# A change to a kernel

A Trainium2 kernel in Tile for eight cores. Each change is traced through the code before it is run; then its result is given, and at the end why.

## The inputs

From the reference program:

~~~python
D_MODEL = 1024
BATCH = 1
SEQ = 1024
DEPTH = 1
CHUNK = 64
Q_BLOCK = 128
HEAD_DIM_RWKV = 64
RWKV_DIM = D_MODEL // 2
RWKV_HEADS = RWKV_DIM // HEAD_DIM_RWKV
DECAY_LORA = 64
ICLR_LORA = 64
GATE_LORA = 160
GN_EPS = 64e-5
MLA_HEADS = D_MODEL // 128
Q_LORA = 384
KV_LORA = 256
QK_NOPE = 64
QK_ROPE = 32
V_HEAD = 64
QK_HEAD = QK_NOPE + QK_ROPE
ROPE_THETA = 10000.0
D_FF = 2752
LN_EPS = 1e-5
RMS_EPS = 1e-6
ALPHA = (2.0 * DEPTH) ** 0.25
BETA = (8.0 * DEPTH) ** -0.25
SHIFT_COLS = 3 * RWKV_DIM + DECAY_LORA + ICLR_LORA + GATE_LORA
MLA_COLS = Q_LORA + KV_LORA + QK_ROPE
IN_COLS = SHIFT_COLS + MLA_COLS + 2 * D_MODEL
kernel_name = "hybrid_rwkv7_mla_macaron_deepnorm"
_first_inputs = setup_float32
~~~

The reference program's inputs, by name, type and shape, before any split over the cores:

~~~text
x: bfloat16 [1, 1024, 1024]
ffn1_w1: bfloat16 [1, 1024, 2752]
ffn1_w3: bfloat16 [1, 1024, 2752]
ffn1_w2: bfloat16 [1, 2752, 1024]
ln1_g: bfloat16 [1, 1024]
ln1_b: bfloat16 [1, 1024]
w_in: bfloat16 [1, 1024, 4544]
mu_shift: bfloat16 [1, 1824]
w0: bfloat16 [1, 512]
w_decay_up: bfloat16 [1, 64, 512]
a0: bfloat16 [1, 512]
w_iclr_up: bfloat16 [1, 64, 512]
w_gate_up: bfloat16 [1, 160, 512]
k_k: bfloat16 [1, 512]
k_a: bfloat16 [1, 512]
r_k: bfloat16 [1, 8, 64]
gn_g: bfloat16 [1, 512]
gn_b: bfloat16 [1, 512]
q_norm_g: bfloat16 [1, 384]
w_q_up: bfloat16 [1, 384, 768]
kv_norm_g: bfloat16 [1, 256]
w_kv_up: bfloat16 [1, 256, 1024]
w_up_rwkv: bfloat16 [1, 512, 1024]
w_up_mla: bfloat16 [1, 512, 1024]
w_o: bfloat16 [1, 1024, 1024]
ln2_g: bfloat16 [1, 1024]
ln2_b: bfloat16 [1, 1024]
ffn2_w1: bfloat16 [1, 1024, 2752]
ffn2_w3: bfloat16 [1, 1024, 2752]
ffn2_w2: bfloat16 [1, 2752, 1024]
ln3_g: bfloat16 [1, 1024]
ln3_b: bfloat16 [1, 1024]
~~~

## The kernel

This version passes the check below. Parts that the changes do not touch are left out, as marked.

~~~python
import numpy as np
import ml_dtypes
import concourse.bass as bass
from concourse import mybir
from concourse.replica_groups import get_hbm_peer
from concourse.libnrt import PhysicalAddress, logical_to_physical_core_id, get_dma_mask_from_physical
BF = mybir.dt.bfloat16
F32 = mybir.dt.float32
AF = mybir.ActivationFunctionType
OP = mybir.AluOpType
AX = mybir.AxisListType
POOL = mybir.EngineType.Pool
# ... lines 13 to 30 left out
def _consts():
# ... lines 32 to 36 left out
    def put(name, a):
        a = np.asarray(a, np.float32)
        cols[name] = (sum(p.shape[1] for p in parts), a.shape[1])
        parts.append(a)
# ... lines 41 to 46 left out
    put("zero", np.zeros((n, n)))
# ... lines 48 to 72 left out
def kernel(tc, ins, outs):
    nc = tc.nc
    V, S, T, P = nc.vector, nc.scalar, nc.tensor, nc.gpsimd
# ... lines 76 to 84 left out
    with (
        tc.sbuf_pool(name="sb", bufs=1) as sb,
        tc.sbuf_pool(name="wp", bufs=WBUFS) as wp,
        tc.sbuf_pool(name="wk", bufs=2) as wk,
        tc.psum_pool(name="ps", bufs=4) as pp,
    ):
# ... lines 91 to 98 left out
        def dma(out, in_):
# ... lines 100 to 103 left out
            if gate[1]:
                if len(loads) >= gate[1]:
                    after(d, loads[-gate[1]], mybir.DependencyClass.Sync)
                loads.append(d)
# ... lines 108 to 113 left out
        def psum(dt=F32, n=512):
            return pp.tile([128, n], dt, name="psA", tag="a", bufs=3)
        def psm(dt=F32, n=512):
            return pp.tile([128, n], dt, name="psM", tag="m", bufs=2)
        def pst_(dt=F32, n=512):
            return pp.tile([128, n], dt, name="psT", tag="t", bufs=2)
        def psg(dt=F32, n=512):
            return pp.tile([128, n], dt, name="psG", tag="g", bufs=1)
        def flat(t):
            return t[:].rearrange("p j t -> p (j t)")
# ... lines 124 to 127 left out
        S.dma_start(out=ident_t[:], in_=id_d[:, :])
        nc.sync.dma_start(out=xp[:], in_=I["x"][bass.ds(128 - par_ * 128, 128), :])
        ident = ident_t[:]
# ... lines 131 to 133 left out
        for c in range(2):
# ... lines 135 to 137 left out
            f1.append((a, b, 256))
        for c0, c1 in ((512, 1024), (1024, FH)):
            f1.append((chunk(w1[:, :, c0:c1], 8, c1 - c0), chunk(w3[:, :, c0:c1], 8, c1 - c0), c1 - c0))
        cst = sb.tile([128, cst_np.shape[1]], BF, name="cst")
        nc.sync.dma_start(out=cst[:], in_=cst_d[:, :])
        def C(name):
            a, w = ccol[name]
            return cst[:, a:a + w]
# ... lines 146 to 148 left out
        P.dma_start(out=prow[0:14, :], in_=mu[0:1792].rearrange("(r f) -> r f", f=128))
        P.dma_start(out=prow[14:15, 0:32], in_=mu[1792:1824].rearrange("(r f) -> r f", r=1))
# ... lines 151 to 162 left out
        P.dma_start(out=ind4[:], in_=ind_d[:, :])
        P.dma_start(out=brow[:, 0, :], in_=I["w0"].rearrange("(r f) -> r f", r=4))
        P.dma_start(out=brow[:, 1, :], in_=I["a0"].rearrange("(r f) -> r f", r=4))
        ctab = sb.tile([128, 40], F32, name="ctab")
        P.dma_start(out=ctab[:], in_=core_d[bass.ds(pid_p, 1), :, :].rearrange("o p f -> (o p) f"))
        w2c = []
        for c in range(2):
            w2c.append(chunk(I["ffn1_w2"][c * 512:(c + 1) * 512, :].rearrange("(j p) d -> p j d", p=128), 4, D))
# ... lines 171 to 173 left out
        w2c.append(t[:].rearrange("p (k f) -> p k f", k=4))
# ... lines 175 to 182 left out
        wA = chunk(win[:, :, MLA0:MLA0 + 512], 8, 512)
        s2 = slot()
        wB = load(s2, 0, win[:, :, MLA0 + 512:MLA0 + 672], 8, 160)
        wqu = load(s2, 1280, I["w_q_up"].rearrange("(k p) f -> p k f", p=128), 3, 768)
        wrkv = {}
        wrkv["k"] = chunk(win[:, :, 512:1024], 8, 512)
        def rsqrt(out, in_, w, eps):
            t = wk.tile([128, 8], F32, name="rs_t")
            V.tensor_scalar(t[:, 0:w], in_, 1.0, eps, OP.mult, OP.add)
            P.tensor_tensor(out, t[:, 0:w], nh1[:].to_broadcast([128, w]), OP.pow)
        epsg = sb.tile([128, 1], F32, name="epsg")
# ... lines 194 to 199 stand in the diff
            st = wk.tile([128, 2, 6], F32, name="ln_st")
            for c in range(2):
                fill(c, slice(c * 512, (c + 1) * 512))
                V.bn_stats(st[:, c, :], u[:, c * 512:(c + 1) * 512])
            ag = wk.tile([128, 2], F32, name="ln_ag")
            V.bn_aggr(ag[:], st[:].rearrange("p a b -> p (a b)"))
            rs = wk.tile([128, 1], F32, name="ln_rs")
            rsqrt(rs[:], ag[:, 1:2], 1, eps)
            sls = [slice(c * 256, (c + 1) * 256) for c in range(4)]
            for c in (0, 3, 1, 2):
                V.scalar_tensor_tensor(u[:, sls[c]], u[:, sls[c]], ag[:, 0:1], lnp[n + "g"][:, sls[c]], OP.subtract, OP.mult)
            for c in (0, 3, 1, 2):
                if c == 3:
                    S.activation(u[:, sls[c]], u[:, sls[c]], AF.Identity, scale=rs[:])
                    P.tensor_tensor(out[:, sls[c]], u[:, sls[c]], lnp[n + "b"][:, sls[c]], OP.add)
                else:
                    V.scalar_tensor_tensor(out[:, sls[c]], u[:, sls[c]], rs[:], lnp[n + "b"][:, sls[c]], OP.mult, OP.add)
# ... lines 217 to 219 left out
        for i, src in enumerate((xo, xp)):
            pt = pst_(BF, 1024)
            for k in range(8):
                T.transpose(pt[:, k * 128:(k + 1) * 128], src[:, k * 128:(k + 1) * 128], ident)
            (V.tensor_copy if i == 0 else S.copy)(xT[:, :, i * 128:(i + 1) * 128], pt[:].rearrange("p (k t) -> p k t", k=8))
        hT = sb.tile([128, 11, 256], BF, name="ffn1_hT", tag="t7")
        j0 = 0
        for a, b, nco in f1:
            for c0 in range(0, nco, 256):
                nw = min(256, nco - c0)
                pa, pb = pst_(), psum()
# ... lines 231 to 237 left out
                si = wk.tile([128, 512], F32, name="ffn_si", tag="si", bufs=3)
                S.activation(si[0:m, 0:n * 256], pa[0:m, 0:n * 256], AF.Silu)
                V.tensor_tensor(hT[0:m, j0:j0 + n, :].rearrange("p j t -> p (j t)"), si[0:m, 0:n * 256],
                                pb[0:m, 0:n * 256], OP.mult)
                j0 += n
        def ffn1_out(t0, last=True):
            po = [psm(), psm()] if last else [psum(), psum()]
# ... lines 245 to 252 left out
        S.copy(pbf[:, 0:512], pq[0][:])
# ... lines 254 to 263 left out
        pst = psum(BF, 1024)
        T.transpose(pst[:, 0:64], prow[:], ident[0:64, 0:64])
# ... lines 266 to 270 left out
        V.tensor_scalar(omu[:], prm[:, 0:15], -1.0, 1.0, OP.mult, OP.add)
# ... lines 272 to 274 left out
        V.tensor_scalar(der[:, 4:8], prm[:, ka0:ka0 + 4], -0.5, 1.0, OP.mult, OP.add)
        rmask = sb.tile([128, 4, 128], BF, name="rmask", tag="tk")
        P.memset(rmask[:], 1.0)
        P.memset(rmask[:, :, 0:1], 0.0)
        for h in range(2):
            T.matmul(po[h][:], lhsT=ident, rhs=prx[:, h * 512:(h + 1) * 512], start=False, stop=True)
        u = sb.tile([128, D], F32, name="u")
        u_first = []
        def fill1(c, sl):
            u_first.append(V.scalar_tensor_tensor(u[:, sl], po[c][:], 0.5 / ALPHA, xo[:, sl], OP.mult, OP.add))
        h1 = sb.tile([128, D], F32, name="h1")
# ... lines 286 to 291 stand in the diff
        layer_norm(u, "ln1", 1e-5 / ALPHA ** 2, h1, fill1, tail)
        gate[0] = u_first[0]
        s1 = slot()
        wC = load(s1, 0, win[:, :, 1536:1824], 8, 288)
        wdec, wicl = s1[:, 2304:2816], s1[:, 2816:3328]
        dma(wdec[0:64, :], I["w_decay_up"])
        dma(wicl[64:128, :], I["w_iclr_up"])
        P.memset(wdec[64:128, :], 0.0)
        P.memset(wicl[0:64, :], 0.0)
        wrkv["v"] = chunk(win[:, :, 1024:1536], 8, 512)
        for c in (0, 3, 1, 2):
            sl = slice(c * 256, (c + 1) * 256)
            (P if c == 3 else V).tensor_tensor(h1l[:, sl], h1[:, sl], h1b[:, sl], OP.subtract)
        pth = [psm(BF, 512), psm(BF, 512)]
        ptl = pst_(BF, 1024)
# ... lines 307 to 319 stand in the diff
            cc.remote_dma_broadcast_einops(halos[:], halo[:], remote_sem=recv, repeat="R p f -> S p R f")
            cc.wait_inc(recv, 16, acquire=[halos[:]])
        hsel = sb.tile([128, 8, 8], F32, name="hsel")
        V.tensor_tensor(hsel[:], halos[:], ctab[:, 32:40].unsqueeze(2).to_broadcast([128, 8, 8]), OP.mult)
        hs1 = sb.tile([128, 8], F32, name="hs1")
        V.tensor_reduce(hs1[:], hsel[:].rearrange("p r k -> p k r"), AX.X, OP.add)
        have_halo = V.tensor_copy(hT1[:, :, 0], hs1[:])
        gate[:] = [have_halo, 1]
        wrkv["r"] = chunk(win[:, :, 0:512], 8, 512)
        s3 = slot()
        wkvu = load(s3, 0, I["w_kv_up"].rearrange("(k p) f -> p k f", p=128), 2, D)
# ... lines 331 to 340 left out
        def proj(w, c0, m, dst):
            for k in range(8):
                T.matmul(dst, lhsT=w[:, k, c0:c0 + m], rhs=hT1[:, k, :], start=(k == 0), stop=(k == 7))
        def shift_a(src, m, mrow):
            t = wk.tile([128, 128], F32, name="sh_t", bufs=2)
            S.activation(t[0:m, :], src[:, 1:129], AF.Identity, scale=omu[0:m, mrow:mrow + 1])
            return t
        def shift(dst, src, m, mrow):
            t = shift_a(src, m, mrow)
            V.scalar_tensor_tensor(dst, src[:, 0:128], prm[0:m, mrow:mrow + 1], t[0:m, :], OP.mult, OP.add)
        def ft(name, dt=F32):
            if name in ("gT", "bg", "RB", "eN"):
                return sb.tile([128, 4, 128], dt, name=name)
            if dt is BF:
                return sb.tile([128, 4, 128], dt, name="b_" + name, tag="b1", bufs=11)
            return sb.tile([128, 4, 128], dt, name="f_" + name, tag="f2", bufs=4)
        def bc(name):
            r, n = prm_rows[name]
            return prm[:, r:r + n].unsqueeze(2).to_broadcast([128, n, 128])
        def proj2(n, jj):
            pr = psm()
            for j in range(2):
                proj(wrkv[n], (2 * jj + j) * 128, 128, pr[:, j * 129:(j + 1) * 129])
            return pr
        def shift2(t, pr, jj, row):
            ts = [shift_a(pr[:, j * 129:(j + 1) * 129], 128, row + 2 * jj + j) for j in range(2)]
            for j in range(2):
                V.scalar_tensor_tensor(t[:, 2 * jj + j, :], pr[:, j * 129:j * 129 + 128],
                                       prm[:, row + 2 * jj + j:row + 2 * jj + j + 1], ts[j][:], OP.mult, OP.add)
# ... lines 370 to 374 left out
        def drain(g):
            for _ in g:
                pass
        idb = ident.unsqueeze(1).to_broadcast([128, 4, 128])
# ... lines 379 to 385 left out
        Cz = sb.tile([128, 4, 2, 128], BF, name="Cz")
# ... lines 387 to 389 left out
        for z in (Cz, Rz):
# ... lines 391 to 393 left out
        with tc.manual_schedule(engines={E.PE, E.DVE, E.Activation, E.Pool}):
            latf = sb.tile([128, 5, 128], BF, name="lath", tag="g0")
            latl = sb.tile([128, 5, 128], BF, name="latl", tag="g1")
            lsq = sb.tile([128, 5, 128], BF, name="lsq", tag="g2")
            plA, plB = pst_(), pst_()
            pl = [plA[:, j * 128:(j + 1) * 128] for j in range(4)] + [plB[:, 0:128]]
            def lat(s, src, js):
                for j in js:
                    w, c = (wA, j * 128) if j < 4 else (wB, 0)
                    for k in range(8):
                        T.matmul(pl[j], lhsT=w[:, k, c:c + 128], rhs=src[:, k, :], start=False, stop=False, skip_group_check=True)
                if 4 in js:
# ... lines 406 to 412 stand in the diff
            pw, pa_ = psum(), psum()
            for p, b in ((pw, 0), (pa_, 1)):
                T.matmul(p[:], lhsT=brow[:, b, :], rhs=ind4[:], start=True, stop=False)
            pc = psum()
            proj(wC, 0, 128, pc[:, 0:129])
            shift(lo[:, 0, :], pc[:, 0:129], 128, 12)
            S.activation(lob[0:64, 0, :], lo[0:64, 0, :], AF.Tanh)
            V.tensor_copy(lob[64:128, 0, :], lo[64:128, 0, :])
            kf = ft("p_k", BF)
            pk0 = proj2("k", 0)
# ... lines 423 to 426 left out
            lw, ta = ft("lw"), ft("ta", BF)
            shift2(kf, pk0, 0, 4)
            S.activation(flat(lw), pw[:], AF.Tanh, scale=0.5)
            pk1 = proj2("k", 1)
            S.activation(flat(ta), pa_[:], AF.Tanh, scale=0.5)
            S.preload_act_table_set("natural_log_exp_and_others")
            V.tensor_scalar(flat(lw), flat(lw), 1.0, None, OP.add)
            Lc = ft("Lc")
            V.tensor_tensor_scan(flat(Lc), flat(rmask), flat(lw), 0.0, OP.mult, OP.add)
            shift2(kf, pk1, 1, 4)
            kk, ksq = ft("kk"), ft("ksq", BF)
            V.tensor_tensor(kk[:], kf[:], bc("k_k"), OP.mult)
            S.activation(eL[:, :, 1:129], Lc[:], AF.Exp, scale=-0.5 * EM05)
            eN = ft("eN")
            S.activation(eN[:], Lc[:], AF.Exp, scale=0.5 * EM05)
# ... lines 442 to 461 stand in the diff
            bh = ft("bh", BF)
            V.scalar_tensor_tensor(flat(bh), flat(kk), 0.5, flat(rn), OP.mult, OP.mult)
            fk, kh = ft("fk", BF), ft("kh", BF)
            V.scalar_tensor_tensor(flat(fk), flat(ta), -1.0, flat(kfh), OP.add, OP.mult)
            P.tensor_tensor(flat(fk), flat(fk), flat(kf), OP.add)
            P.tensor_tensor(flat(kh), flat(fk), flat(eN), OP.mult)
            ng0 = prm_rows["q_norm_g"][0]
            rms = sb.tile([128, 2], F32, name="rms")
            rst = sb.tile([128, 2], F32, name="rst")
            qpe = sb.tile([128, 9, 32], F32, name="qpe", tag="g3")
            def latf_out(j):
                S.activation(latf[:, j, :], pl[j], AF.Identity, scale=prm[:, ng0 + j:ng0 + j + 1])
            for j in range(4):
                latf_out(j)
            AA = sb.tile([128, 2, 8, 128], BF, name="AA", tag="u")
            ATc, ALc = AA[:, 0], AA[:, 1]
# ... lines 478 to 480 left out
            def heads(p, lh, z, g, swap=False):
                for i in range(4):
                    h = 4 * g + i
                    a, b = lh[:, h // 2, :], z[:, h // 2, h % 2, :]
                    T.matmul(p[:, i * 128:(i + 1) * 128], lhsT=b if swap else a, rhs=a if swap else b, start=True, stop=True)
            def masked(dst, p, mask, g):
                V.tensor_tensor(dst[:, 4 * g:4 * g + 4, :], p[:].rearrange("p (h t) -> p h t", h=4),
                                C(mask).unsqueeze(1).to_broadcast([128, 4, 128]), OP.mult)
            def masked_slow(dst, p, mask, g):
                dv = dst[:, 4 * g:4 * g + 4, :]
                S.copy(dv, p[:].rearrange("p (h t) -> p h t", h=4))
                P.tensor_tensor(dv, dv, C(mask).unsqueeze(1).to_broadcast([128, 4, 128]), OP.mult)
            def unmasked(dst, p, g):
                S.copy(dst[:, 4 * g:4 * g + 4, :], p[:].rearrange("p (h t) -> p h t", h=4))
            lv = {}
            def level(l, g, eng, src):
                t = sb.tile([128, 4, 128], BF, name="lv%d_%d" % (l, g))
                eng.tensor_tensor(t[:], src, C("lv%d" % l).unsqueeze(1).to_broadcast([128, 4, 128]), OP.mult)
                lv[l, g] = t
            Dm, Dt, pt_ = [None, None], [None, None], []
            for g in range(2):
# ... lines 502 to 518 stand in the diff
            elb = eL[:, :, 128:129].to_broadcast([128, 4, 128])
            rf = ft("p_r", BF)
            for g in range(2):
# ... lines 522 to 527 stand in the diff
                p = psg(BF, 1024) if g == 0 else psum(BF, 1024)
# ... lines 529 to 535 stand in the diff
            ut = [wk.tile([128, 2, 256], BF, name="Y%d" % g, bufs=1) for g in range(2)]
            def product(g, l, mat, rhs, mask, odd, dst):
                p = psum()
                for i in range(4):
                    T.matmul(p[:, i * 64:(i + 1) * 64], lhsT=mat[:, 4 * g + i, :], rhs=half(rhs[g][:, i, :], l, odd),
                             start=True, stop=True)
                mk = half(C(mask), l, odd).unsqueeze(1).to_broadcast([128, 4, 64 >> l, 1 << l])
                V.tensor_tensor(dst[g][:, l % 2, :].rearrange("p (h n b) -> p h n b", h=4, b=1 << l),
                                p[:, 0:256].rearrange("p (h n b) -> p h n b", h=4, b=1 << l), mk, OP.mult)
            def grow(g, l, mat, d, z, odd):
                p = psum()
                T.matmul(p[:, 0:256], lhsT=ident, rhs=half(flat(d[g]), l, odd), start=True, stop=False)
# ... lines 548 to 550 left out
                S.copy(half(flat(d[g]), l, odd), p[:, 0:256].rearrange("p (n b) -> p n b", b=1 << l))
            def inverse():
                for l in range(1, 6):
                    if l < 5:
                        for g in range(2):
                            product(g, l, ATc, Dm, "lv%d" % l, 0, zt)
                    if l == 1:
                        unmasked(ALc, pals[0], 0)
                        p = psum()
                        heads(p, bh, Cz, 1, True)
                        unmasked(ALc, p, 1)
# ... lines 562 to 567 left out
                    yield
                    for g in range(2):
                        grow(g, l, Dm, Dt, ut, 1)
                    yield
            X = sb.tile([128, 8, 128], BF, name="X", tag="r2")
            tok = {}
            def token_major(n, src):
                ptt = psm(BF, 1024)
                for j in range(4):
                    T.transpose(ptt[:, j * 128:(j + 1) * 128], src[:, j, :], ident)
                t = sb.tile([128, 512], BF, name="tok_" + n, tag="tk" if n == "k" else "tok_" + n)
# ... lines 579 to 587 stand in the diff
                P.tensor_tensor(bT[:], bh[:], elb, OP.mult)
                yield
                pk_ = []
                for g in range(2):
                    p = psm()
                    heads(p, kh, Cz, g)
                    pk_.append(p)
                    yield
                    masked_slow(AKc, p, "masksu", g)
                    if g == 0:
                        P.tensor_tensor(kT[:], kh[:], elb, OP.mult)
                out = token_major("v", vf)
# ... lines 600 to 605 left out
                for g in range(2):
                    p = psm()
                    for i in range(4):
                        h = 4 * g + i
                        j, par = h // 2, h % 2
                        T.matmul(p[:, i * 128:i * 128 + 64], lhsT=Cz[:, j, par, :], rhs=ident[:, par * 64:par * 64 + 64],
# ... lines 612 to 615 left out
                    S.activation(X[:, 4 * g:4 * g + 4].rearrange("p h f -> p (h f)"), p[:], AF.Copy, scale=-1.0)
                out = token_major("k", kT)
                for g in range(2):
                    level(6, g, P, ATc[:, 4 * g:4 * g + 4, :])
                yield
                out()
                for jj in range(2):
                    pr = proj2("r", jj)
                    yield
                    shift2(rf, pr, jj, 0)
                for par in range(2):
                    ps_ = slice(par * 64, par * 64 + 64)
# ... lines 628 to 635 stand in the diff
                            T.matmul(p[:, j * 128:(j + 1) * 128], lhsT=wG[q][:, k, j * 128:(j + 1) * 128], rhs=hi[:, k, :],
                                     start=(k == 0), stop=(k == 7))
                        yield
                    S.activation(tg[:, 4 * q:4 * q + 4, :].rearrange("p j t -> p (j t)"), p[:], AF.Tanh, scale=0.5)
                    yield
            RB, bg, gT = ft("RB", BF), ft("bg", BF), ft("gT", BF)
            def gate_side():
                pc2 = psg()
                proj(wC, 128, 128, pc2[:, 0:129])
                proj(wC, 256, 32, pc2[0:32, 129:258])
                yield
                t1_, t2_ = shift_a(pc2[:, 0:129], 128, 13), shift_a(pc2[0:32, 129:258], 32, 14)
                V.scalar_tensor_tensor(lo[:, 1, :], pc2[:, 0:128], prm[:, 13:14], t1_[:], OP.mult, OP.add)
                V.scalar_tensor_tensor(lo[0:32, 2, :], pc2[0:32, 129:257], prm[0:32, 14:15], t2_[0:32, :], OP.mult, OP.add)
                yield
                S.activation(sg[:, 0, :], lo[:, 1, :], AF.Tanh, scale=0.5)
                S.activation(sg[0:32, 1, :], lo[0:32, 2, :], AF.Tanh, scale=0.5)
                P.tensor_scalar(lob[:, 1, :], sg[:, 0, :], 0.5, 0.5, OP.mult, OP.add)
                P.tensor_scalar(lob[0:32, 2, :], sg[0:32, 1, :], 0.5, 0.5, OP.mult, OP.add)
# ... lines 655 to 662 left out
                S.copy(flat(gT), pg[:])
                yield
            def bonus():
                rk, rk2 = ft("rk", BF), ft("rk2", BF)
                P.tensor_tensor(flat(rk), flat(rf), flat(fk), OP.mult)
                P.tensor_tensor(rk2[:], rk[:], bc("r_k"), OP.mult)
                yield
                yield
                pb_ = psg()
                T.matmul(pb_[:], lhsT=C("bones"), rhs=flat(rk2), start=True, stop=True)
                yield
                V.tensor_tensor(flat(bg), pb_[:], flat(vf), OP.mult)
                P.tensor_tensor(bg[:], bg[:], bc("gn_b"), OP.add)
                P.tensor_tensor(flat(bg), flat(bg), flat(gT), OP.mult)
# ... lines 677 to 685 stand in the diff
                latf_out(4)
                S.copy(qpe[:, 8, :], plB[:, 128:160])
                for j in range(5):
                    S.activation(lsq[:, j, :], pl[j], AF.Square)
                for j in range(2):
                    latl_out(j)
                yield
                pk = psg()
                for j in range(3):
                    T.matmul(pk[:, 64:65], lhsT=lsq[:, j, :], rhs=C("ones")[:, 0:1], start=(j == 0), stop=(j == 2))
                for j in range(2):
# ... lines 697 to 705 stand in the diff
                def q_out(hs, pqv):
                    S.activation(snd[:, hs, 0:64], pqv[:, :, 0:64], AF.Identity, scale=rst[:, 0:1])
                    S.activation(qpe[:, hs, :], pqv[:, :, 64:96], AF.Identity, scale=rst[:, 0:1])
                    yield
                    V.scalar_tensor_tensor(snd[:, hs, 96:160], pqv[:, :, 0:64], rst[:, 0:1], snd[:, hs, 0:64], OP.mult, OP.subtract)
                def kv_out(hs, pkvv):
                    S.activation(snd[:, hs, 192:256], pkvv[:, :, 0:64], AF.Identity, scale=rst[:, 1:2])
                    S.activation(snd[:, hs, 384:448], pkvv[:, :, 64:128], AF.Identity, scale=rst[:, 1:2])
                    yield
                    V.scalar_tensor_tensor(snd[:, hs, 288:352], pkvv[:, :, 0:64], rst[:, 1:2], snd[:, hs, 192:256], OP.mult,
                                           OP.subtract)
# ... lines 717 to 721 left out
                for n, g in (("q", 0), ("q", 1), ("k", 0), ("k", 1)):
# ... lines 723 to 725 left out
                    p = pst_()
# ... lines 727 to 732 left out
                    todo.append((q_out if n == "q" else kv_out)(hs, p[:, 0:w].rearrange("p (h f) -> p h f", h=4)))
                    flush()
                    if (n, g) == ("k", 0):
                        cosb = ctab[:, 0:16].unsqueeze(1).to_broadcast([128, 9, 16])
                        sinb = ctab[:, 16:32].unsqueeze(1).to_broadcast([128, 9, 16])
# ... lines 738 to 746 left out
                V.tensor_tensor(rp[:, :, 16:32], rt[:, 2], rt[:, 3], OP.add)
                kp = rp[:, 8:9, :].to_broadcast([128, 8, 32])
                yield
                S.copy(snd[:, :, 64:96], rp[:, 0:8, :])
                S.copy(snd[:, :, 256:288], kp)
                yield
                V.tensor_tensor(snd[:, :, 160:192], rp[:, 0:8, :], snd[:, :, 64:96], OP.subtract)
                V.tensor_tensor(snd[:, :, 352:384], kp, snd[:, :, 256:288], OP.subtract)
                with tc.collective(replica_groups=G8, shared_outs=[rcv[:]], sems=1, stream="qkv") as cc:
                    (recv,) = cc.sems
                    cc.remote_dma_broadcast_einops(rcv[:], snd[:], remote_sem=recv, rearrange="R p S f -> S p R f")
                    cc.wait_inc(recv, 16, acquire=[rcv[:]])
                yield
            g_rhs, g_mla = rhs(), mla()
            g_gate = gates()
# ... lines 762 to 768 stand in the diff
                for g in range(2):
                    p = psm()
                    heads(p, bh, Rz, g)
                    masked(ATr, p, "maskiu", g)
                    yield
                for g in range(2):
                    p = psm()
                    heads(p, kh, Rz, g)
                    masked_slow(AKr, p, "maskiu", g)
                    yield
            W = sb.tile([128, 8, 128], BF, name="W", tag="W")
            def solve():
                xs, ys = [None, None], [None, None]
                for g in range(2):
                    px = psm()
                    xs[g] = wk.tile([128, 4, 128], BF, name="Z%d" % g, bufs=1)
                    for i in range(4):
                        T.matmul(px[:, i * 128:(i + 1) * 128], lhsT=Dt[g][:, i, :], rhs=X[:, 4 * g + i, :], start=True, stop=True)
                    (S.copy if g == 0 else V.tensor_copy)(flat(xs[g]), px[:])
                yield
                for g in range(2):
                    py = psm()
                    for i in range(4):
                        T.matmul(py[:, i * 128:(i + 1) * 128], lhsT=lv[6, g][:, i, :], rhs=xs[g][:, i, :], start=True, stop=True)
                    ys[g] = wk.tile([128, 4, 128], BF, name="Y%d" % g, bufs=1)
                    (S.copy if g == 0 else V.tensor_copy)(flat(ys[g]), py[:])
                yield
                for g in range(2):
                    pw2 = psm()
                    T.matmul(pw2[:], lhsT=ident, rhs=flat(xs[g]), start=True, stop=False)
                    for i in range(4):
# ... lines 800 to 806 stand in the diff
                    t = sb.tile([96, 8, 128], BF, name="T_" + n, tag=tg_)
                    p = pst_(BF, 1024)
                    for i in range(8):
                        T.transpose(p[0:96, i * 128:(i + 1) * 128], rcv[:, i, o:o + 96], ident)
                    (S.copy if n[0] == "q" else V.tensor_copy)(flat(t), p[0:96, :])
                    qk[n] = flat(t)
                    yield
            drain(g_mla)
            g_qk = qk_t()
            merge(solve(), (g_qk, 1), (g_gate, 1))
            pm, pm2 = psm(), psm()
            for h in range(8):
# ... lines 819 to 823 left out
                T.matmul(o, lhsT=ident[:, par * 64:par * 64 + 64], rhs=dP[:, j, par * 64:par * 64 + 64],
# ... lines 825 to 829 left out
            for par in range(2):
                ps_ = slice(par * 64, par * 64 + 64)
                V.tensor_copy(msgv[ps_, :, par, par * 64:par * 64 + 64], pmv[ps_])
                S.copy(msgv[ps_, :, par, 128:192], pmv2[ps_])
# ... lines 834 to 838 left out
            drain(g_qk)
# ... lines 840 to 842 left out
            def attend(i):
                nk = 128 * (i + 1)
                qs = slice(i * 128, i * 128 + 128)
                mx = wk.tile([128, 8], F32, name="mx", bufs=4)
                pss = []
                for b, c0 in enumerate(range(0, nk, 512)):
                    c1 = min(nk, c0 + 512)
                    ps_s = psum()
                    w = c1 - c0
                    T.matmul(ps_s[:, 0:w], lhsT=qk["qh"][:, qs], rhs=qk["kh"][:, c0:c1], start=True, stop=False)
                    if c1 == nk:
                        T.matmul(ps_s[:, w - 64:w], lhsT=C("amaskl")[0:96, :], rhs=C("amaskr")[0:96, :], start=False,
                                 stop=False, skip_group_check=True)
                    T.matmul(ps_s[:, 0:w], lhsT=qk["ql"][:, qs], rhs=qk["kh"][:, c0:c1], start=False, stop=False)
                    T.matmul(ps_s[:, 0:w], lhsT=qk["qh"][:, qs], rhs=qk["kl"][:, c0:c1], start=False, stop=True)
                    V.reduce_max(mx[:, b:b + 1], ps_s[:, 0:w], AX.X)
                    pss.append((ps_s, c0, w))
# ... lines 860 to 863 left out
                pr_ = wk.tile([128, 1024], BF, name="prob", tag="si", bufs=3)
                for b, (ps_s, c0, w) in enumerate(pss):
                    S.activation(pr_[:, c0:c0 + w], ps_s[:, 0:w], AF.Exp, bias=mx[:, 2:3], scale=SCALE,
                                 accum_out=mx[:, 3 + b:4 + b])
                yield
                if len(pss) == 2:
                    V.tensor_tensor(mx[:, 3:4], mx[:, 3:4], mx[:, 4:5], OP.add)
                V.reciprocal(mx[:, 5:6], mx[:, 3:4])
                ptp = pst_(BF, 1024)
                for c in range(i + 1):
                    T.transpose(ptp[:, c * 128:(c + 1) * 128], pr_[:, c * 128:(c + 1) * 128], ident)
                pT = wk.tile([128, 8, 128], BF, name="probT")
                (V.tensor_copy if i % 2 else S.copy)(pT[:, 0:i + 1, :].rearrange("p a b -> p (a b)"), ptp[:, 0:nk])
                yield
                po_ = pst_()
# ... lines 879 to 881 left out
            def attention(blocks):
                live = []
                for i in list(blocks) + [None, None]:
                    if i is not None:
                        live.append(attend(i))
# ... lines 887 to 890 left out
            def scan():
                for c in range(7):
                    pS = psm()
                    T.matmul(pS[:, 0:64], lhsT=ident, rhs=mrc[:, c, 128:192], start=True, stop=False)
# ... lines 895 to 897 left out
            def output_side():
# ... lines 899 to 904 left out
                for par in range(2):
                    ps_ = slice(par * 64, par * 64 + 64)
                    V.tensor_tensor(RB[ps_], pRv[ps_], Rz[ps_, :, par, :], OP.add)
                yield
            src_ = sb.tile([128, 8, 64], BF, name="Src", tag="g3")
            def tail_streams():
                yield from receptance()
                yield from output_side()
                yield from scan()
# ... lines 914 to 919 left out
                T.matmul(pY[:], lhsT=C("zero"), rhs=cst[:, 0:512], start=True, stop=False)
# ... lines 921 to 927 left out
                yield
                for h in range(8):
                    T.matmul(py(h), lhsT=src_[:, h, :], rhs=RB[:, h // 2, :], start=False, stop=False, skip_group_check=True)
                T.matmul(pY[:], lhsT=C("zero"), rhs=cst[:, 0:512], start=False, stop=True)
                S.copy(flat(yb), pY[:])
                yield
                pyc = psm()
                T.matmul(pyc[:], lhsT=C("cen"), rhs=flat(yb), start=True, stop=True)
                S.activation(flat(ysq), pyc[:], AF.Square)
                yield
# ... lines 938 to 946 stand in the diff
            orc = sb.tile([128, 8, 64], BF, name="orc", tag="g1")
            with tc.collective(replica_groups=G8, shared_outs=[orc[:]], sems=1, stream="att") as cc:
# ... lines 949 to 964 stand in the diff
                for i in range(4):
                    d = (4 * g + i) * 128
                    for k in range(4):
                        T.matmul(p[:, i * 128:(i + 1) * 128], lhsT=w[:, k, d:d + 128], rhs=src[:, k, :],
                                 start=(k == 0), stop=(k == 3))
            for g in range(2):
                p = psum()
# ... lines 972 to 983 stand in the diff
                sl = slice(g * 512, (g + 1) * 512)
                t = wk.tile([128, 512], F32, name="mixt", tag="si", bufs=3)
                V.scalar_tensor_tensor(t[:], tg[:, 8 + 4 * g:12 + 4 * g, :].rearrange("p j t -> p (j t)"), 1.0, p[:], OP.add,
                                       OP.mult)
                V.tensor_tensor(flat(mxb)[:, sl], t[:], flat(mix)[:, sl], OP.add)
            po = [pst_(), pst_()]
            for k0 in (0, 4):
                for h, k in [(h, k) for h in range(2) for k in range(k0, k0 + 4)]:
                    T.matmul(po[h][:], lhsT=mxb[:, k, :], rhs=wo[k // 4][:, k % 4, h * 512:(h + 1) * 512],
                             start=(k == 0), stop=(k == 7))
        u2 = sb.tile([128, D], F32, name="u")
        def fill2(c, sl):
            V.scalar_tensor_tensor(u2[:, sl], po[c][:], 0.5 / ALPHA, h1[:, sl], OP.mult, OP.add)
        h2 = sb.tile([128, D], F32, name="h1")
        h2b = sb.tile([128, D], BF, name="h1b")
        def tail2(c, sl):
            S.copy(h2b[:, sl], h2[:, sl])
        layer_norm(u2, "ln2", 1e-5 / ALPHA ** 2, h2, fill2, tail2)
        hT2 = sb.tile([128, 8, 128], BF, name="hT2", tag="m0")
        pth = [psum(BF, 512), psum(BF, 512)]
        for c in (0, 1, 6, 7, 2, 3, 4, 5):
            o = (c % 4) * 128
            T.transpose(pth[c // 4][:, o:o + 128], h2b[:, c * 128:(c + 1) * 128], ident)
        V.tensor_copy(hT2[:, 0:4, :].rearrange("p k t -> p (k t)"), pth[0][:])
        S.copy(hT2[:, 4:8, :].rearrange("p k t -> p (k t)"), pth[1][:])
# ... lines 1009 to 1012 left out
        for c in range(6):
# ... lines 1014 to 1017 left out
            f2.append((chunk(w1[:, :, c0:c0 + nco], 8, nco), chunk(w3[:, :, c0:c0 + nco], 8, nco), nco))
        w2c = []
        for c in range(5):
            w2c.append(chunk(I["ffn2_w2"][c * 512:(c + 1) * 512, :].rearrange("(j p) d -> p j d", p=128), 4, D))
# ... lines 1022 to 1024 left out
        w2c.append(t[:].rearrange("p (k f) -> p k f", k=4))
        load_ln("ln3")
        hT = sb.tile([128, 22, 128], BF, name="ffn2_hT", tag="t7")
        for c in range(6):
            a, b, nco = f2[c]
            pa, pb = pst_(), psum()
# ... lines 1031 to 1036 left out
            si = wk.tile([128, 512], F32, name="ffn_si", tag="si", bufs=3)
            for m, j0, j1 in ([(128, 0, 4)] if nco == 512 else [(128, 0, 1), (64, 1, 2)]):
                sl = slice(j0 * 128, j1 * 128)
                S.activation(si[0:m, sl], pa[0:m, sl], AF.Silu)
                V.tensor_tensor(hT[0:m, c * 4 + j0:c * 4 + j1, :].rearrange("p j t -> p (j t)"),
                                si[0:m, sl], pb[0:m, sl], OP.mult)
# ... lines 1043 to 1050 left out
        def fill3(c, sl):
            V.scalar_tensor_tensor(u3[:, sl], po[c][:], 0.5 / ALPHA, h2[:, sl], OP.mult, OP.add)
        ot = sb.tile([128, D], BF, name="h1b")
        layer_norm(u3, "ln3", 1e-5 / ALPHA ** 2, ot, fill3)
        ev = [sb.tile([128, D], BF, name="ev%d" % r, tag=t_) for r, t_ in enumerate(("q0", "q1", "q2", "q3", "r2", "W", "m1", "tg"))]
# ... lines 1056 to 1075 left out
~~~

## The check

Each version is built for the chip and then run in the instruction-level simulator with its race detector on. The run must end, and the outputs must be finite and agree with the reference within bounds. A version can fail by a data race, a semaphore race, a deadlock, NaN or inf, wrong values, a read of memory that it has not written, or a refusal by the build. The simulator fills memory that was never written with NaN and refuses most reads of bytes that still belong to an earlier tile. Tile gives a tile its slot at its first write; tiles of one tag take their slots in the order in which the code first writes them, while other ready work may be reordered; a deadlock over slots is found when the kernel is built. The race detector takes semaphore waits and drains, with what follows from them, as order. Queue order serves between TensorE's matmuls and transposes, except in the row-tile case below; on another engine it does not order a compute instruction's write after an earlier compute instruction's read, whatever the distance. It also counts as data races, when nothing orders them, two engines on one PSUM bank and 32-partition quadrant, reads included; two matmuls from different row tiles of one tiling mode into one bank and quadrant; and two Pool instructions in which different Q7 cores both read or both write the same 16 partitions, the cores being counted from each operand's start partition. A wait on an engine's compute instruction covers its earlier compute instructions. Most reads of SBUF or PSUM bytes last written under another tensor's name are refused, padding included.

## Change 1, to the kernel above

~~~diff
--- before.py
+++ after.py
@@ -194,6 +194,8 @@
         P.memset(epsg[:], 64e-5)
         c8l2 = sb.tile([128, 1], F32, name="c8l2")
         P.memset(c8l2[:], 8.0 * float(np.log(2.0)))
+        eps6 = sb.tile([128, 1], F32, name="eps6")
+        P.memset(eps6[:], 1e-6)
         nh1 = sb.tile([128, 1], F32, name="nh1")
         P.memset(nh1[:], -0.5)
         def layer_norm(u, n, eps, out, fill, tail=None):
@@ -286,6 +288,7 @@
         h1b = sb.tile([128, D], BF, name="h1b")
         h1l = sb.tile([128, D], BF, name="h1l", tag="m0")
         hT1 = sb.tile([128, 8, 129], BF, name="hT1")
+        hi = sb.tile([128, 8, 128], BF, name="hi")
         lT1 = sb.tile([128, 8, 128], BF, name="lT1", tag="m1")
         def tail(c, sl):
             S.copy(h1b[:, sl], h1[:, sl])
@@ -307,13 +310,14 @@
         for c in (0, 1, 6, 7, 2, 3, 4, 5):
             o = (c % 4) * 128
             T.transpose(pth[c // 4][:, o:o + 128], h1b[:, c * 128:(c + 1) * 128], ident)
-        V.tensor_copy(hT1[:, 0:4, 1:129], pth[0][:].rearrange("p (k t) -> p k t", k=4))
-        S.copy(hT1[:, 4:8, 1:129], pth[1][:].rearrange("p (k t) -> p k t", k=4))
+        V.tensor_copy(hi[:, 0:4, :], pth[0][:].rearrange("p (k t) -> p k t", k=4))
+        S.copy(hi[:, 4:8, :], pth[1][:].rearrange("p (k t) -> p k t", k=4))
         for c in range(8):
             T.transpose(ptl[:, c * 128:(c + 1) * 128], h1l[:, c * 128:(c + 1) * 128], ident)
         lT1_i = S.copy(flat(lT1), ptl[:])
         halo = sb.tile([128, 8], BF, name="halo")
-        V.tensor_copy(halo[:], hT1[:, :, 128])
+        V.tensor_copy(halo[:], hi[:, :, 127])
+        V.tensor_copy(hT1[:, :, 1:129], hi[:])
         halos = sb.tile([128, 8, 8], BF, name="halos")
         with tc.collective(replica_groups=G8, shared_outs=[halos[:]], sems=1, stream="halo") as cc:
             (recv,) = cc.sems
@@ -406,7 +410,6 @@
                     for k in range(8):
                         T.matmul(plB[:, 128:160], lhsT=src[:, k, :], rhs=wB[:, k, 128:160], start=False, stop=False,
                                  skip_group_check=True)
-            hi = hT1[:, :, 1:129]
             T.matmul(plA[:], lhsT=C("zero"), rhs=cst[:, 0:512], start=True, stop=False)
             T.matmul(plB[:], lhsT=C("zero"), rhs=cst[:, 0:512], start=True, stop=False)
             lat(0, hi, (0, 1, 2, 3, 4))
@@ -442,20 +445,31 @@
             S.activation(flat(ksq), flat(kk), AF.Square)
             kfh = ft("kfh", BF)
             P.tensor_tensor(kfh[:], kf[:], der[:, 0:4].unsqueeze(2).to_broadcast([128, 4, 128]), OP.mult)
-            lat(1, lT1[:], (0, 1))
+            vf = ft("p_v", BF)
+            raw = wk.tile([128, 4, 129], BF, name="sh_0", tag="si", bufs=3)
+            t1 = wk.tile([128, 4, 128], F32, name="sh_1", tag="si", bufs=3)
+            t2 = wk.tile([128, 4, 128], F32, name="sh_2", tag="si", bufs=3)
+            raw_out = []
+            def vproj(jj):
+                pr = proj2("v", jj)
+                raw_out.append((raw[:, 2 * jj:2 * jj + 2, :], pr[:, 0:258].rearrange("p (j t) -> p j t", j=2)))
+            vproj(0)
+            lat(1, lT1[:], (0,))
             pn = psum()
             T.matmul(pn[:], lhsT=C("bones"), rhs=flat(ksq), start=True, stop=True)
-            lat(1, lT1[:], (2, 3))
+            lat(1, lT1[:], (1, 2, 3))
             T.matmul(plA[:], lhsT=C("zero"), rhs=cst[:, 0:512], start=False, stop=True)
+            vproj(1)
             rn = ft("rn")
             ke, ab = ft("ke"), ft("ab")
             V.tensor_tensor(ke[:], kk[:], eL[:, :, 0:128], OP.mult)
             V.tensor_scalar(flat(rn), pn[:], 1e-24, None, OP.max)
             V.scalar_tensor_tensor(flat(ab), flat(ta), 1.0, flat(eN), OP.add, OP.mult)
             V.tensor_tensor(flat(kk), flat(kk), flat(ab), OP.mult)
+            S.copy(*raw_out[0])
             S.activation(flat(rn), flat(rn), AF.Ln, scale=65536.0)
             S.activation(flat(rn), flat(rn), AF.Exp, scale=-0.5, bias=c8l2[:])
-            S.preload_act_table_set("exp_and_others")
+            S.copy(*raw_out[1])
             for par, eng in ((1, P), (0, V)):
                 ps_ = slice(par * 64, par * 64 + 64)
                 eng.tensor_tensor(Cz[ps_, :, par, :], ke[ps_], rn[ps_], OP.mult)
@@ -502,17 +516,6 @@
                 p = psum()
                 heads(p, bh, Cz, g)
                 pt_.append(p)
-            lat(1, lT1[:], (4,))
-            T.matmul(plB[:], lhsT=C("zero"), rhs=cst[:, 0:512], start=False, stop=True)
-            pal = psum()
-            heads(pal, bh, Cz, 0, True)
-            vf = ft("p_v", BF)
-            raw = wk.tile([128, 4, 129], BF, name="sh_0", tag="si", bufs=3)
-            t1 = wk.tile([128, 4, 128], F32, name="sh_1", tag="si", bufs=3)
-            t2 = wk.tile([128, 4, 128], F32, name="sh_2", tag="si", bufs=3)
-            def vproj(jj):
-                pr = proj2("v", jj)
-                S.copy(raw[:, 2 * jj:2 * jj + 2, :], pr[:, 0:258].rearrange("p (j t) -> p j t", j=2))
             def latl_out(j):
                 V.scalar_tensor_tensor(latl[:, j, :], pl[j], prm[:, ng0 + j:ng0 + j + 1], latf[:, j, :], OP.mult, OP.subtract)
             bT, kT, dP = ft("bT", BF), ft("kT", BF), ft("dP", BF)
@@ -522,6 +525,12 @@
                 level(0, g, V, pt_[g][:].rearrange("p (h t) -> p h t", h=4))
                 Dt[g] = wk.tile([128, 4, 128], BF, name="Dt%d" % g, bufs=1)
                 V.tensor_tensor(Dt[g][:], lv[0, g][:], idb, OP.add)
+            for g in range(2):
+                V.tensor_copy(ATc[:, 4 * g:4 * g + 4, :], pt_[g][:].rearrange("p (h t) -> p h t", h=4))
+            lat(1, lT1[:], (4,))
+            T.matmul(plB[:], lhsT=C("zero"), rhs=cst[:, 0:512], start=False, stop=True)
+            pal = psum()
+            heads(pal, bh, Cz, 0, True)
             pals = [pal]
             for g in range(2):
                 Dm[g] = wk.tile([128, 4, 128], BF, name="Dm%d" % g, bufs=1)
@@ -529,7 +538,6 @@
                 for i in range(4):
                     T.transpose(p[:, i * 128:(i + 1) * 128], Dt[g][:, i, :], ident)
                 S.copy(flat(Dm[g]), p[:, 0:512])
-                unmasked(ATc, pt_[g], g)
             def half(ap, l, odd):
                 return ap.rearrange("p (n two b) -> p n two b", two=2, b=1 << l)[:, :, odd, :]
             zt = [wk.tile([128, 2, 256], BF, name="Z%d" % g, bufs=1) for g in range(2)]
@@ -579,9 +587,6 @@
                 tok[n] = t
                 return lambda: S.copy(t[:], ptt[:, 0:512])
             def rhs():
-                vproj(0)
-                yield
-                vproj(1)
                 P.tensor_tensor(t1[:], raw[:, :, 1:129], omu[:, 8:12].unsqueeze(2).to_broadcast([128, 4, 128]), OP.mult)
                 P.tensor_tensor(t2[:], raw[:, :, 0:128], prm[:, 8:12].unsqueeze(2).to_broadcast([128, 4, 128]), OP.mult)
                 P.tensor_tensor(flat(vf), flat(t1), flat(t2), OP.add)
@@ -628,8 +633,8 @@
                     P.tensor_tensor(Rz[ps_, :, par, :], rf[ps_], eL[ps_, :, 1:129], OP.mult)
                 yield
             tg = sb.tile([128, 16, 128], BF, name="tg")
-            def gate_tiles():
-                for q in range(4):
+            def gate_tiles(qs):
+                for q in qs:
                     p = psg()
                     for j in range(4):
                         for k in range(8):
@@ -677,9 +682,10 @@
                 P.tensor_tensor(gT[:], gT[:], bc("gn_g"), OP.mult)
                 yield
             def gates():
+                yield from gate_tiles((0, 1))
                 yield from gate_side()
                 yield from bonus()
-                yield from gate_tiles()
+                yield from gate_tiles((2, 3))
             snd = sb.tile([128, 8, 448], BF, name="snd", tag="t7")
             rcv = sb.tile([128, 8, 448], BF, name="rcv")
             def mla():
@@ -697,9 +703,9 @@
                     T.matmul(pk[:, 65:66], lhsT=lsq[:, 3 + j, :], rhs=C("ones")[:, 0:1], start=(j == 0), stop=(j == 1))
                 latl_out(2)
                 yield
-                V.tensor_scalar(rms[:, 0:1], pk[:, 64:65], 1.0 / 384, 1e-6, OP.mult, OP.add)
-                V.tensor_scalar(rms[:, 1:2], pk[:, 65:66], 1.0 / 256, 1e-6, OP.mult, OP.add)
-                P.tensor_tensor(rst[:], rms[:], nh1[:].to_broadcast([128, 2]), OP.pow)
+                S.activation(rms[:, 0:1], pk[:, 64:65], AF.Ln, scale=1.0 / 384, bias=eps6[:])
+                S.activation(rms[:, 1:2], pk[:, 65:66], AF.Ln, scale=1.0 / 256, bias=eps6[:])
+                S.activation(rst[:], rms[:], AF.Exp, scale=-0.5)
                 latl_out(3)
                 latl_out(4)
                 todo = []
@@ -762,7 +768,7 @@
             for n, _ in enumerate(inverse()):
                 next(g_mla, 0)
                 next(g_rhs, 0)
-                if n >= 13:
+                if n >= 5:
                     next(g_gate, 0)
             drain(g_rhs)
             def receptance():
@@ -800,7 +806,6 @@
                         T.matmul(pw2[:, i * 128:(i + 1) * 128], lhsT=Dt[g][:, i, :], rhs=ys[g][:, i, :], start=False, stop=(i == 3))
                     (S.copy if g == 0 else V.tensor_copy)(W[:, 4 * g:4 * g + 4].rearrange("p h f -> p (h f)"), pw2[:])
                 yield
-            tg = sb.tile([128, 16, 128], BF, name="tg")
             qk = {}
             def qk_t():
                 for n, o, tg_ in (("qh", 0, "q0"), ("kh", 192, "q1"), ("ql", 96, "q2"), ("kl", 288, "q3")):
@@ -938,9 +943,16 @@
                 pvr = psm()
                 T.matmul(pvr[:], lhsT=C("bones"), rhs=flat(ysq), start=True, stop=True)
                 V.tensor_tensor(flat(yc), pyc[:], flat(gT), OP.mult)
-                out_["pvr"] = pvr
-                yield
-            out_ = {}
+                yield
+                drain(g_gate)
+                S.preload_act_table_set("natural_log_exp_and_others")
+                yr = ft("yr")
+                S.activation(flat(yr), pvr[:], AF.Ln, scale=1.0 / 64, bias=epsg[:])
+                S.activation(flat(yr), flat(yr), AF.Exp, scale=-0.5)
+                V.tensor_tensor(flat(yc), flat(yc), flat(yr), OP.mult)
+                V.tensor_tensor(flat(yz), flat(yc), flat(bg), OP.add)
+                yield
+            yz = ft("yz", BF)
             yb, ysq, yc = ft("yb", BF), ft("ysq", BF), ft("yc")
             g_tail = tail_streams()
             merge(attention(range(7, -1, -1)), (g_tail, 1), (g_gate, 1))
@@ -949,16 +961,7 @@
                 (recv,) = cc.sems
                 cc.remote_dma_broadcast_einops(orc[:], osd[:], remote_sem=recv, rearrange="R p S f -> S p R f")
                 cc.wait_inc(recv, 16, acquire=[orc[:]])
-            drain(g_gate)
-            S.preload_act_table_set("natural_log_exp_and_others")
             drain(g_tail)
-            pvr = out_["pvr"]
-            yr = ft("yr")
-            S.activation(flat(yr), pvr[:], AF.Ln, scale=1.0 / 64, bias=epsg[:])
-            S.activation(flat(yr), flat(yr), AF.Exp, scale=-0.5)
-            V.tensor_tensor(flat(yc), flat(yc), flat(yr), OP.mult)
-            yz = ft("yz", BF)
-            V.tensor_tensor(flat(yz), flat(yc), flat(bg), OP.add)
             mix = sb.tile([128, 8, 128], BF, name="mix", tag="r2")
             mxb = sb.tile([128, 8, 128], BF, name="mxb", tag="m1")
             def up(w, src, g, p):
@@ -972,12 +975,14 @@
                 up(wur, yz, g, p)
                 V.scalar_tensor_tensor(flat(mix)[:, g * 512:(g + 1) * 512],
                                        tg[:, 4 * g:4 * g + 4, :].rearrange("p j t -> p (j t)"), 1.0, p[:], OP.add, OP.mult)
-            oT = ft("oT", BF)
-            p = pst_(BF, 1024)
-            orf = orc[:].rearrange("p h f -> p (h f)")
-            for j in range(4):
-                T.transpose(p[:, j * 128:(j + 1) * 128], orf[:, j * 128:(j + 1) * 128], ident)
-            S.copy(flat(oT), p[:, 0:512])
+                if g == 1:
+                    continue
+                oT = ft("oT", BF)
+                p = pst_(BF, 1024)
+                orf = orc[:].rearrange("p h f -> p (h f)")
+                for j in range(4):
+                    T.transpose(p[:, j * 128:(j + 1) * 128], orf[:, j * 128:(j + 1) * 128], ident)
+                S.copy(flat(oT), p[:, 0:512])
             for g in range(2):
                 p = psum()
                 up(wum, oT, g, p)
~~~

### Trace

**1. Hunks in order.**
- 194: adds `eps6`, [128,1] F32, memset by Pool.
- 286, 307: new tile `hi` (8×128 BF, 2 KiB). The transposes now go to `hi`, `halo` reads column 127, and a DVE copy fills `hT1[:, :, 1:129]`.
- 406: the `hi` view of `hT1` is removed.
- 442: both `vproj` calls move up (tag m), with the `raw` copies deferred on Activation. The `lat(1, ...)` split changes and the `exp_and_others` preload goes.
- 502, 522, 529: `lat(1,(4,))` and `pal` move behind DVE copies of `ATc`. The old ATc copies on Activation go.
- 579, 628, 677: `rhs` loses its `vproj` calls. `gate_tiles` takes a list, and tiles 0 and 1 precede `gate_side`.
- 697: `rst` becomes Ln then Exp on Activation.
- 762: gates start at n >= 5. 800: the second `tg` goes.
- 938, 949: `yr` and `yz` move into the tail, after `drain(g_gate)`.
- 972: `oT` is built between the two `up(wur)` groups.

**2. hi and hT1.** Are all bytes of `hi` written before they are read? `V.tensor_copy(hi[:, 0:4, :], ...)` and `S.copy(hi[:, 4:8, :], ...)` cover k = 0..7, t = 0..127. Old `hT1[:, :, 128]` held token 127, which is now `hi[:, :, 127]`. `hT1` columns 1..128 come from one DVE copy and column 0 from `have_halo`. `proj` reads all 129 columns, each written under the name `hT1`. The old and new `hi` agree in shape [128, 8, 128]. Growth is 2 KiB plus a small tile; the total cannot be formed from the printed lines.

**3. The early v projections.** Tag m has two banks. In order, `pk0` and `pk1` are written, then `vproj(0)` and `vproj(1)`. Could `vproj(0)` wait for a release that stands behind it? `shift2(kf, pk0, 0, 4)` and `shift2(kf, pk1, 1, 4)` both stand earlier on Activation and DVE, so both banks come free.

`raw_out[0]` is copied ahead of the Ln of `rn`, and `raw_out[1]` after the Exp. The Ln waits on DVE's `max` of `pn`, whose matmul precedes `vproj(1)`, so there is no cycle. Each `pr` is read over 0:258, exactly the two 129-column groups. The second group's start clears only bits, as the Trainium skill's PSUM page states, and the first group is already complete.

`raw` takes a tag-si slot of 2048 bytes and needs 1032. `t1` and `t2` follow it from Pool in `rhs`, so the first-write order is still raw, t1, t2. `rhs` reads all of `raw` after both copies.

**4. The latent accumulation.** `plA` receives `lat(1)` for j = 0, then 1, 2, 3, and then the closing zero matmul, all on TensorE before `latf_out(0..3)`. `plB` gets j = 4 and its close before `inverse` starts. Its first readers are `latf_out(4)` and the `qpe` copy, inside `mla`. `mla` is a generator, so those readers run only at the first `next(g_mla, 0)`. Every addend still arrives.

**5. pt_ and pal.** Tag a has three banks: `pn`, `pt_[0]`, `pt_[1]`. `pal` needs `pn`'s bank, released by the `max` on DVE, which is earlier. The g = 1 transpose tile then needs `pt_[0]`'s bank, read by `level(0, ...)` and by the ATc copy, both on DVE and both written before that transpose. The Dt ops on DVE need nothing later from TensorE.

ATc is filled for heads 0..3 and 4..7 in bf16 from PSUM, a legal DVE read. Both readers of `pt_` are DVE, so no second engine reads it. `AA` takes tag `u`; the old `u` finished in layer_norm. This part holds.

**6. The single g bank.** Can `pk` of `mla` be opened while a gate tile holds it? `gate_tiles` yields after each j, so its `p` stays open over four steps. `mla`: n=0 ends after the two `latl_out` calls; n=1 writes `pk`; n=2 reads it in the two Ln activations. The gate starts at n=5, three trips later. The printed projections of `mla` use `pst_`, `inverse` uses `psum` and `rhs` uses `psm`. The g = 0 Dm transpose is copied out before the loop. The bank therefore changes hands cleanly.

**7. Gate order against rhs.** Two tiles take ten `next` calls (4 + 1 each), n = 5..14, so `gate_side` can start at n = 15 at the earliest. `bonus` reads `rf`, which needs at least three gate_side steps more, so n >= 18. If `inverse` ends sooner, `drain(g_rhs)` precedes it. By n = 18 `rhs`, with roughly ten printed yields, has written `rf` through `shift2`. Lines 562 to 567, which may add yields, and 600 to 605 are left out; either branch puts the writes first.

Is `gT` ready for `pyc * gT`? The merges over solve, attention and tail (receptance 4 yields, scan 7) give more calls than the roughly ten that gate_side and bonus need. The body of `merge` is left out.

**8. wG slots.** Tiles 0 and 1 now run before the last reads of `wC` in `gate_side` and perhaps of `wrkv["r"]`. Were `wG[0]` or `wG[1]` loaded into s1's slot, a cycle would close. The allocation of wG and `WBUFS` is left out. The printed order puts wA, s2, k and s1 first. wA and k are finished early, while s2's `wqu` is consumed in `mla`. No printed line shows the collision; this stays the open risk.

**9. Activation functions.** Ln on `pk[:, 64:65]` takes `bias=eps6[:]`, [128,1] in SBUF, written by Pool long before. exp(-0.5 ln(x/384 + 1e-6)) equals the old power. The skill's ScalarE page measures Exp error up to 165 ULP, about 2e-5 relative, which is small beside bf16. The later Tanh has lost its preload, but that page says a load is put before every activation that needs one.

**10. tg and the tail.** The removed second `tg` leaves the first tile as both the written and the read one, 16 blocks by q = 0..3. `drain(g_gate)` runs inside `g_tail` while `g_gate` is suspended, which is legal. `pvr` stays in its m bank until the Ln; the remaining gate tiles use g, so they need no m bank. `bg` is final before `yz`. `yz` comes after `yb` and `ysq` and before `oT` in tag b1, the old order.

**11. oT.** In the g = 0 trip `p` is rebound only after the `mix` op has read it, and g = 1 takes a fresh `psum()`. `oT` waits for `orc`, whose collective is already issued. It is complete before `up(wum, oT, ...)`.

**12. Weighing.** No certain fault was found. The riskiest new accesses are the early gate tiles. Their bank is closed by the `pk` reads at n=2 against `if n >= 5`, while their weight slots rest on left-out lines. A deadlock there is the leading alternative, ahead of space. The forecast is a pass.

Verdict before the run: it passes the check (chance of passing: 77 in 100).

### Result

The version passed the check.

## Why change 1 passed

A near version read memory that it had not written, or went out of bounds:

~~~text
concourse.bass_interp.WorkerFailure: Worker process crashed during simulation: 1 (exit code 1), 2 (exit code 1), 3 (exit code 1), 4 (exit code 1), 5 (exit code 1), 6 (exit code 1), 7 (exit code 1), 8 (exit code 1)
Worker 1 raised RuntimeError: Attempt to read data for sbuf tensor tg_1543 (id: 148) accessed memory that's potentially conflicting with
- tg_1040 (line 635, id: 130)
(The other workers' errors are in this exception's `raised`, and on stderr.)
~~~

From that version to this one:

~~~diff
--- before.py
+++ after.py
@@ -807,5 +807,4 @@
                     (S.copy if g == 0 else V.tensor_copy)(W[:, 4 * g:4 * g + 4].rearrange("p h f -> p (h f)"), pw2[:])
                 yield
-            tg = sb.tile([128, 16, 128], BF, name="tg")
             qk = {}
             def qk_t():
~~~

The easiest break was the name `tg`. `gate_tiles` is a closure, so it uses whatever `tg` names when each step runs. Change 1 runs `gate_tiles((0, 1))` from `if n >= 5`, inside the loop over `inverse()`, which stands before the old second `tg = sb.tile([128, 16, 128], BF, name="tg")`. It also deletes that second line, so all four quarters of `tg` and the later reads of `tg[:, 4 * g:4 * g + 4, :]` and `tg[:, 8 + 4 * g:12 + 4 * g, :]` use one tile.

The near version kept the line. The quarters it wrote before that line, quarter 0 at least, went to the first tile, `tg_1040`, while later code saw `tg_1543`, another tile under the same name. The message reports a read of `tg_1543` in bytes that conflict with `tg_1040`; the read is likely the `mix` one of blocks 0 to 7. The deciding rule is the check's: most reads of bytes last written under another tensor's name are refused. That the name is looked up when the step runs is Python's rule, and the two tiles in the message agree with it.

The earlier kernel held both lines safely because `gate_tiles()` came last in `gates`, after `gate_side` and `bonus`, with the gates starting only at `n >= 13`. Its tile writes likely all followed the rebinding.

On a chip. No chip run of this version is shown, and a pass in the simulator leaves that open.

The trace in hindsight. The forecast was right. Step 10 decided it: one `tg` is "both the written and the read one". It did not mention the closure or the earlier writes, and step 12 ranked the early gate tiles as riskiest for their bank and weight slots, not for the tile that they write.

Step 7 is false where it says `rhs` has "roughly ten printed yields": seven are printed (one after `bT`, two in the `pk_` loop, one after `level(6, ...)`, two in the `r` loop, one at the end). Its conclusion survives: `drain(g_rhs)` covers the case where `inverse` ends first.

Step 7's "scan 7" and "roughly ten" rest on left-out lines, as does its use of `merge`; step 8 rests on the unseen `wG` allocation and `WBUFS`. The pass settles the deadlock doubt of step 8, the space doubt of step 2 and the `gT` order, for this version in the simulator.

To carry over. When a change moves a generator's steps earlier, look for every rebinding of the tile names it captures between its first step and the last read, and check that writer and reader see one tile.
